# A change to a kernel

A Trainium2 kernel in raw Bass. Each change is traced through the code before it is run; then its result is given, and at the end why.

## The inputs

From the reference program:

~~~python
D_MODEL = 1024
BATCH = 1
SEQ = 1024
DEPTH = 2
DEC_BATCH = 8
DEC_SEQ = 8
PAST_LEN = 4096
PAGE_SIZE = 128
N_META = 16
W_A = D_MODEL // 4
W_B = D_MODEL // 4
W_C = D_MODEL // 2
D_MIX = W_A + W_B + W_C
H_A = 4
BW_A = W_A // H_A
CONV_W = 4
LRU_C = 8.0
HD_B = 64
H_B = W_B // HD_B
LORA_W = 32
LORA_A = 32
GN_EPS = 64e-5
H_C = 8
V_DIM = W_C // H_C
NOPE_DIM = 64
ROPE_DIM = 32
Q_RANK = D_MODEL // 4
KV_RANK = D_MODEL // 4
ROPE_THETA = 10000.0
Q_BLOCK = 128
ATTN_SCALE = (NOPE_DIM + ROPE_DIM) ** -0.5
DN_ALPHA = (2 * DEPTH) ** 0.25
DN_BETA = (8 * DEPTH) ** -0.25
_SEG = (W_A, W_A, W_B, W_B, Q_RANK, KV_RANK, ROPE_DIM, W_C)
D_IN = sum(_SEG)
SPLIT_IDX = tuple(int(i) for i in np.cumsum(_SEG)[:-1])
F32 = jnp.float32
NEG_INF = -1e30
kernel_name = 'hymba_rglru_rwkv7_mla_step'
~~~

The reference program's inputs, by name, type and shape:

~~~text
x_prompt: float32 [1, 1024, 1024]
x_sample: float32 [8, 8, 1024]
cache_ckv: float32 [2, 320, 128, 256]
cache_krope: float32 [2, 320, 128, 32]
state_conv: float32 [2, 8, 3, 256]
state_lru: float32 [2, 8, 256]
state_shift: float32 [2, 8, 256]
state_wkv: float32 [2, 8, 4, 64, 64]
page_table: int32 [8, 32]
meta_tokens: float32 [16, 1024]
w_in: float32 [2, 1024, 2080]
conv_w: float32 [2, 4, 256]
conv_b: float32 [2, 256]
lru_wr: float32 [2, 4, 64, 64]
lru_br: float32 [2, 256]
lru_wi: float32 [2, 4, 64, 64]
lru_bi: float32 [2, 256]
lru_lambda: float32 [2, 256]
rk_mix: float32 [2, 5, 256]
rk_wr: float32 [2, 256, 256]
rk_wk: float32 [2, 256, 256]
rk_wv: float32 [2, 256, 256]
rk_w0: float32 [2, 256]
rk_w1: float32 [2, 256, 32]
rk_w2: float32 [2, 32, 256]
rk_a0: float32 [2, 256]
rk_a1: float32 [2, 256, 32]
rk_a2: float32 [2, 32, 256]
rk_kk: float32 [2, 256]
rk_ka: float32 [2, 256]
rk_rk: float32 [2, 4, 64]
rk_gn_g: float32 [2, 256]
rk_gn_b: float32 [2, 256]
q_norm: float32 [2, 256]
kv_norm: float32 [2, 256]
w_uq: float32 [2, 256, 768]
w_uk: float32 [2, 256, 8, 64]
w_uv: float32 [2, 256, 8, 64]
w_out: float32 [2, 1024, 1024]
ln_g: float32 [2, 1024]
ln_b: float32 [2, 1024]
~~~

## The kernel

This version passes the check below. Parts that the changes do not touch are left out, as marked.

~~~python
from contextlib import ExitStack
import numpy as np
import concourse.bass as bass
from concourse import mybir
F32 = mybir.dt.float32
I32 = mybir.dt.int32
U32 = mybir.dt.uint32
ALU = mybir.AluOpType
ACT = mybir.ActivationFunctionType
AX = mybir.AxisListType.X
P = 128
DEPTH = 2
# ... lines 13 to 16 left out
NB, TS = 8, 8
NS = NB * TS
T = TP + NS
NG = 3
G = T // NG
GP = TP - 2 * G
WA = 256
CW = 4
LRU_C = 8.0
H_B, HD = 4, 64
LORA = 32
GN_EPS = 64e-5
H_C, NOPE, ROPE, VD = 8, 64, 32, 64
R = 256
# ... lines 31 to 35 left out
Z_TILES = ["ua0", "ua1", "kr", "ckv0", "ckv1", "cq0", "cq1", "ub0", "ub1",
# ... lines 37 to 41 left out
CH = 32
RT_P = -(-TP // P)
RT = RT_P + NB * CH // P
RROWS = RT * P
RS0 = RT_P * P
PF = {}
for _n, _w in (("conv_w", 2 * CW), ("conv_b", 2), ("br", 2), ("bi", 2), ("lam", 2), ("mix", 10),
               ("qn", 2), ("kvn", 2)):
    PF[_n] = sum(w for _, w in PF.values()), _w
# ... lines 51 to 54 left out
C_ROPE = C_SQ
C_ROW = C_ROPE + T
C_NEW = C_ROW + RT
C_EPS = C_NEW + NS
C_N = C_EPS + 4
KEYS = 4
def constants():
# ... lines 62 to 76 left out
    inv = np.power(np.float32(10000.0), np.float32(-2.0) * np.arange(half, dtype=np.float32) / np.float32(ROPE))
# ... lines 78 to 92 left out
def carve(work, *shapes):
    at, out = 0, []
    for shape in shapes:
        n = int(np.prod(shape))
        v = work[:, at:at + n]
        at += n
        if len(shape) == 2:
            v = v.rearrange("p (a b) -> p a b", a=shape[0])
        elif len(shape) == 3:
            v = v.rearrange("p (a b c) -> p a b c", a=shape[0], b=shape[1])
        elif len(shape) == 4:
            v = v.rearrange("p (a b c d) -> p a b c d", a=shape[0], b=shape[1], c=shape[2])
        out.append(v)
    assert at <= WORK, at
    return out
def par(m, name, n):
    a = PF[name][0] + n
    return m.pfs[:, a:a + 1]
class Memory:
    pass
def decoder(nc, consts, xT, x_tok, w_z, lru_w, pf, prow, lnrow, sconv, slru, sshift,
# ... lines 114 to 116 left out
    with ctx:
# ... lines 118 to 126 left out
        def sb(name, shape, dt=F32):
            return ctx.enter_context(nc.sbuf_tensor(name, shape, dt))
        m.layer_sems = []
        def sem(name, per_layer=True):
            s = ctx.enter_context(nc.semaphore(name))
            if per_layer:
                m.layer_sems.append(s.num)
            return s
        m.sem = sem
        m.psum = ctx.enter_context(nc.psum_tensor("psum", [P, 8, 512], F32))
        m.bank = [m.psum[:, i, :] for i in range(8)]
        m.const = sb("const_sb", [P, C_N])
        m.mixed = sb("mixed", [P, DK, T])
        m.ub = sb("ub", [P, 2, 1 + RROWS])
# ... lines 141 to 145 left out
        m.pfs = sb("pfs", [P, NPF])
# ... lines 147 to 152 left out
        with nc.Block() as block:
            @block.sync
            def _(sp):
                sp.dma_start(m.const[:, :], m.consts).then_inc(s_const, 16)
# ... lines 157 to 181 left out
def project_block(nc, m):
    sem, layer, const = m.sem, m.layer, m.const
# ... lines 184 to 209 left out
    mixed, ub, ckv, cq, kr = m.mixed, m.ub, m.ckv, m.cq, m.kr
# ... lines 211 to 221 left out
    with nc.Block() as block:
        @block.sync
        def _(sp):
            sp.dma_start(m.pfs[:, :], m.pf[layer]).then_inc(s_par, 16)
# ... lines 226 to 254 left out
        def _(pool):
# ... lines 256 to 258 left out
            for i, x in enumerate((ckv, cq)):
                pool.wait_ge(s_ze, Z_TILES.index(("ckv1", "cq1")[i]) + 1)
                for n in range(NG):
                    if i or n:
                        pool.wait_ge(s_aux, AUX_AT["norm", i] + n)
# ... lines 264 to 273 left out
        def _(pe):
            for job, i in Z_JOBS:
                if job == "z":
# ... lines 277 to 281 left out
                    rows = slice(64, P) if Z_TILES[i] == "kr" else slice(0, P)
# ... lines 283 to 304 left out
        def _(act):
            act.wait_ge(s_par, N_PAR)
            nc.scalar.activation(lam[:, 0, :], m.pfs[:, PF["lam"][0]:PF["lam"][0] + 2], ACT.Abs).then_inc(s_lam, 1)
            act.wait_ge(s_lam, 1)
            nc.scalar.activation(lam[:, 1, :], lam[:, 0, :], ACT.Exp, scale=-1.0).then_inc(s_lam, 1)
            act.wait_ge(s_c8, 1)
            nc.scalar.activation(lam[:, 3, :], lam[:, 2, :], ACT.Ln).then_inc(s_lam, 1)
            for job, i in Z_JOBS:
                name = Z_TILES[i]
                if job == "z":
# ... lines 315 to 317 left out
                    for n in range(NG):
                        src = bank[n][:, 0:G]
# ... lines 320 to 337 left out
                if job == "gate":
                    for n in range(6):
                        act.wait_ge(s_aux, AUX_AT[job, i] + n + 1)
                        nc.scalar.activation((r_sb, i_sb)[n // 3][:, i, span(n % 3)], aux[n % 2][:, 0:G],
                                             ACT.Sigmoid, bias=par(m, ("br", "bi")[n // 3], i)).then_inc(s_auxe, 1)
                if job == "tanh":
                    act.wait_ge(s_c8, 6)
                    act.wait_ge(s_auxe, 12)
                    for b in range(2):
                        nc.scalar.activation(th[:, b, :], r_sb[:, b, :], ACT.Tanh,
                                             scale=c8[:, 1, b:b + 1]).then_inc(s_tanh, 1)
                if job == "exp":
                    act.wait_ge(s_tanh, 2)
                    for b in range(2):
                        nc.scalar.activation(r_sb[:, b, :], r_sb[:, b, :], ACT.Exp,
                                             scale=c8[:, 0, b:b + 1]).then_inc(s_exp, 1)
# ... lines 354 to 357 left out
                if job == "norm":
                    for n in range(NG):
# ... lines 360 to 363 left out
                        nc.scalar.activation(root[:, k % 2, :], aux[(AUX_AT[job, i] + n) % 2][:, 0:G], ACT.Sqrt,
                                             scale=1.0 / R, bias=const[:, C_EPS:C_EPS + 1]).then_inc(s_auxe, 1)
        @block.vector
        def _(dve):
            chain = [0]
            def link(ins):
                chain[0] += 1
                ins.then_inc(s_dve, 1)
                dve.wait_ge(s_dve, chain[0])
            nc.vector.memset(ua[:, :, 0:CX], 0.0)
            dve.wait_ge(s_lam, 2)
            nc.vector.tensor_scalar(lam[:, 2, :], lam[:, 1, :], 1.0, None, ALU.add).then_inc(s_c8, 1)
            dve.wait_ge(s_lam, 3)
            nc.vector.tensor_scalar(lam[:, 4, :], lam[:, 2, :], -1.0, 1e-30, ALU.add, ALU.max).then_inc(s_c8, 1)
# ... lines 378 to 384 left out
            nc.vector.tensor_tensor(lam[:, 7, :], lam[:, 5, :], lam[:, 6, :], ALU.add).then_inc(s_c8, 1)
# ... lines 386 to 404 left out
            nc.vector.tensor_tensor(kr[64:96, :], kr[64:96, :], mixed[64:96, 5, :], ALU.add).then_inc(s_kr, 1)
# ... lines 406 to 411 left out
            def normalise(i):
                x, gain = (ckv, "kvn") if i == 0 else (cq, "qn")
                for n in range(NG):
                    k = NG * i + n
                    dve.wait_ge(s_auxe, AUX_AT["norm", i] + n + 1)
# ... lines 417 to 423 left out
            for b in range(2):
                dve.wait_ge(s_mult, b + 1)
                a, bb = r_sb[:, b, :], i_sb[:, b, :]
# ... lines 427 to 432 left out
                nc.vector.tensor_tensor(smp(bb)[:, :, 0:1], smp(bb)[:, :, 0:1], sl, ALU.add)
                link(nc.vector.memset(first, 0.0))
                link(nc.vector.tensor_tensor_scan(xc[:, b, :], a, bb, 0.0, ALU.mult, ALU.add))
                nc.vector.tensor_copy(hend[:, b, 0:1], xc[:, b, TP - 1:TP])
                nc.vector.tensor_copy(hend[:, b, 1:1 + NB].rearrange("p (s o) -> p s o", o=1),
                                      smp(xc[:, b, :])[:, :, TS - 1:TS]).then_inc(s_h, 1)
            for b in range(2):
# ... lines 440 to 456 stand in the diff
    s_mix = sem("s_mix")
    s_lo1 = sem("s_lo1")
    s_lo1e = sem("s_lo1e")
    s_rkv = sem("s_rkv")
    s_rkve = sem("s_rkve")
    s_lo2 = sem("s_lo2")
    s_lo2e = sem("s_lo2e")
    s_ex = sem("s_ex")
    s_sg = sem("s_sg")
    s_cum = sem("s_cum")
    s_p = sem("s_p2")
    s_ss = sem("s_ss")
    s_rn = sem("s_rn")
    s_km = sem("s_km")
    s_pk = sem("s_pk")
    s_keys = sem("s_keys")
# ... lines 473 to 476 left out
    s_prode = sem("s_prode")
    s_pe = {k: sem("s_pe_" + k) for k in SOLVE}
    s_ev = {k: sem("s_ev_" + k) for k in SOLVE}
    s_z0 = sem("s_z0")
    s_rd = sem("s_rd")
# ... lines 482 to 490 stand in the diff
    s_ofe = sem("s_ofe")
    s_dve = sem("s_dve2")
    s_pool = sem("s_pool2")
# ... lines 494 to 506 stand in the diff
        return x.rearrange("p (o n) -> p o n", o=1).to_broadcast([P, 2, P])
    def heads(x):
        return x.rearrange("p (h j) -> p h j", h=H_B)
    def per_head(x):
        return x.rearrange("p (h o) -> p h o", o=1).to_broadcast([P, H_B, HD])
    def prm(n, k=1):
        return prow[:, n:n + k, :].rearrange("p a b -> p (a b)")
    def head(hf, p):
        return slice((2 * hf + p) * HD, (2 * hf + p + 1) * HD)
    def chunk(t, c):
        return t * (P // CH) + c
    NP_CH = RT_P * P // CH
    def state_in(q):
        return s_run[:, q % 2] if q < NP_CH else s_in[:, q - NP_CH]
    def state_out(q):
        return s_run[:, (q + 1) % 2] if q < NP_CH - 1 else s_out[:, q - NP_CH + 1]
    def run(stages):
        for stage, t, k in RWKV_ORDER:
            if stage in stages:
                stages[stage](t, k)
    with nc.Block() as block:
        @block.sync
        def _(sp):
            for dst, src in ((rkw, m.rk_w), (w1, m.rk_w1), (w2[0:LORA], m.rk_w2), (prow, m.prow), (s_in, m.swkv)):
                sp.dma_start(dst, src[layer]).then_inc(s_ld, 16)
            sp.wait_ge(s_state, RT * P // CH + 1)
            sp.dma_start(m.o_wkv[layer], s_out).then_inc(s_sto, 16)
            sp.wait_ge(s_sto, 16)
        @block.gpsimd
        def _(pool):
            chain = [0]
            def link(ins):
# ... lines 539 to 548 stand in the diff
                link(nc.gpsimd.tensor_tensor(rk, r_sb, km, ALU.mult))
                nc.gpsimd.tensor_tensor(rk, rk, prm(4), ALU.mult)
                nc.gpsimd.tensor_tensor(bh[:, b], bb, dec[:, 3], ALU.mult)
                nc.gpsimd.tensor_tensor(kh[:, b], km, dec[:, 3], ALU.mult)
                nc.gpsimd.tensor_tensor(rt, r_sb, dec[:, 0], ALU.mult).then_inc(s_pk, 1)
            def norm(t, _):
                pool.wait_ge(s_var, t + 1)
# ... lines 556 to 562 stand in the diff
            def proj(t, _):
                pe.wait_ge(s_mix, t + 1)
                if t >= 1:
                    pe.wait_ge(s_fla, t)
                    pe.wait_ge(s_flv, t)
                    pe.wait_ge(s_p, t)
                for i, x in enumerate((1, 4)):
                    for k in range(2):
                        last = nc.tensor.matmul(bank[5][0:LORA, i * P:(i + 1) * P], w1[:, k, i * LORA:(i + 1) * LORA],
                                                xm[:, x, k, :], start=k == 0, stop=k == 1)
# ... lines 573 to 577 left out
                last.then_inc(s_rkv, 1)
            def lora(t, _):
# ... lines 580 to 584 left out
            def decay(t, _):
                pe.wait_ge(s_sg, t + 1)
                pe.wait_ge(s_rkve, t + 1)
# ... lines 588 to 594 left out
            def flip(t, _):
                pe.wait_ge(s_keys, t + 1)
                pe.wait_ge(s_pk, t + 1)
                pe.wait_ge(s_p, t + 1)
                for hf in range(2):
                    for i, x in enumerate((nkt[:, t % 2], rt, bt, kt)):
                        last = nc.tensor.transpose(bank[5 + hf][:, i * P:(i + 1) * P], x[:, hf * P:(hf + 1) * P],
                                                   ident)
                last.then_inc(s_fl, 1)
# ... lines 604 to 611 stand in the diff
                f = fm[:, t % 2, hf]
                for p in range(2):
                    r = slice(64 * p, 64 * p + 64)
                    for i in range(2):
                        last = nc.tensor.matmul(bank[p][:, i * 2 * P:(i + 1) * 2 * P], f[r, (2 + i) * P:(3 + i) * P],
# ... lines 617 to 623 left out
                        last = nc.tensor.matmul(bank[2 + hf][:, p * P:(p + 1) * P], lhs[:, hf, p, :],
                                                rhs[:, hf, p, :], start=True, stop=True)
                    last.then_inc(s_pe[name], 1)
                return stage
            def turn(t, hf):
# ... lines 629 to 640 stand in the diff
                    if zi == 0:
                        pe.wait_ge(s_z0, 2 * t + hf + 1)
                    pe.wait_ge(before, 2 * t + hf + 1)
                    for p in range(2):
                        nc.tensor.transpose(bank[2 + hf][:, p * P:(p + 1) * P], power[:, hf, p, :], ident)
# ... lines 646 to 650 left out
            def inv(t, hf):
                pe.wait_ge(s_ev["n8"], 2 * t + hf + 1)
# ... lines 653 to 655 left out
                last.then_inc(s_pe["inv"], 1)
            def sol(t, hf):
                pe.wait_ge(s_ev["inv"], 2 * t + hf + 1)
# ... lines 659 to 668 left out
            def eys(t, hf):
                pe.wait_ge(s_ev["y"], 2 * t + hf + 1)
                for p in range(2):
                    last = nc.tensor.matmul(out_both(hf, p), net[:, hf, p, :], both(y, hf, p), start=True, stop=True)
                last.then_inc(s_pe["ey"], 1)
            def wus(t, hf):
                pe.wait_ge(s_ev["ey"], 2 * t + hf + 1)
                for p in range(2):
                    last = nc.tensor.matmul(out_both(hf, p), z[:, hf, 3, p * P:(p + 1) * P], both(ey, hf, p),
                                            start=True, stop=True)
                last.then_inc(s_pe["wu"], 1)
            def wts(t, hf):
                pe.wait_ge(s_ev["wu"], 2 * t + hf + 1)
                nc.tensor.transpose(bank[2 + hf][:, 0:P], wu[:, hf, 0, :], ident).then_inc(s_pe["wt"], 1)
            def read(t, c):
# ... lines 684 to 701 stand in the diff
                if q >= 1:
                    pe.wait_ge(s_state, q + 1)
                rows = slice(CH * c, CH * (c + 1))
                for hf in range(2):
                    for p in range(2):
# ... lines 707 to 727 stand in the diff
                 "n2": square("n2", ndt, nd, s_ev["turn"]), "n2t": turn_and_add("n2t", n2, 0, s_ev["n2"]),
                 "n4": square("n4", n2t, n2, s_ev["n2t"]), "n4t": turn_and_add("n4t", n4, 1, s_ev["n4"]),
                 "n8": square("n8", n4t, n4, s_ev["n4t"]), "inv": inv, "y": sol, "ey": eys, "wu": wus, "wt": wts,
                 "read": read, "write": write, "out": out, "gate": gate})
        @block.scalar
        def _(act):
            bank = m.bank
            def proj(t, _):
                act.wait_ge(s_lo1, t + 1)
                nc.scalar.activation(tw[0:LORA, 0, :], bank[5][0:LORA, 0:P], ACT.Tanh)
                nc.scalar.copy(tw[0:LORA, 1, :], bank[5][0:LORA, P:2 * P]).then_inc(s_lo1e, 1)
                act.wait_ge(s_rkv, t + 1)
                if t >= 1:
                    act.wait_ge(s_keys, t)
# ... lines 742 to 758 stand in the diff
            def turn(t, hf):
                act.wait_ge(s_pe["turn"], 2 * t + hf + 1)
                nc.scalar.copy(nd[:, hf].rearrange("p a b -> p (a b)"), bank[2 + hf][:, 0:2 * P])
                nc.scalar.copy(akv[:, hf].rearrange("p a b -> p (a b)"), bank[2 + hf][:, 2 * P:3 * P]) \
                    .then_inc(s_ev["turn"], 1)
            def take(name, to, w=2 * P):
                def stage(t, hf):
                    act.wait_ge(s_pe[name], 2 * t + hf + 1)
# ... lines 767 to 780 stand in the diff
            chain = [0]
            def link(ins):
# ... lines 783 to 799 stand in the diff
            def decay(t, _):
# ... lines 801 to 834 stand in the diff
            def prod(t, hf):
                dve.wait_ge(s_prod, 2 * t + hf + 1)
                ab = m.psum[:, 0:2, 0:P]
                nc.vector.tensor_tensor(ndt[:, hf], ab, halves(sqc(C_MD)), ALU.mult)
# ... lines 839 to 845 stand in the diff
            def turn(t, hf):
                dve.wait_ge(s_prode, 2 * t + hf + 1)
                nc.vector.tensor_tensor(z[:, hf, 0, :].rearrange("p (a n) -> p a n", a=2), ndt[:, hf],
                                        halves(ident), ALU.add).then_inc(s_z0, 1)
            def factor(name, zi, turned, before):
                def stage(t, hf):
# ... lines 852 to 857 left out
                    nc.vector.tensor_tensor(z[:, hf, zi + 1, :], z[:, hf, zi, :], bank[2 + hf][:, at:at + 2 * P],
                                            ALU.add).then_inc(s_ev[name], 1)
                return stage
            def wus(t, hf):
                dve.wait_ge(s_pe["wu"], 2 * t + hf + 1)
                nc.vector.tensor_tensor(wu[:, hf].rearrange("p a b -> p (a b)"), y[:, hf].rearrange("p a b -> p (a b)"),
# ... lines 864 to 870 stand in the diff
                    m.psum[rows, 0:2, 0:P].rearrange("p b (f j) -> p b f j", f=2),
                    wu[rows, :, 1, :].rearrange("p f (b j) -> p b f j", b=2), ALU.add).then_inc(s_u, 1)
            def write(t, c):
                q = chunk(t, c)
# ... lines 875 to 887 stand in the diff
                for h in range(H_B):
# ... lines 889 to 905 stand in the diff
                    nc.vector.tensor_tensor(y_, y_, src[:, :, 0:n], ALU.mult).then_inc(s_ofe, 1)
                else:
                    lo = TP + (t - RT_P) * (P // CH) * TS
                    for k in range(2):
                        y_ = m.mixed[:, 2 + k, lo:lo + P // CH * TS].rearrange("p (s t) -> p s t", t=TS)
                        last = nc.vector.tensor_tensor(
                            y_, y_, src[:, k, :].rearrange("p (s t) -> p s t", t=CH)[:, :, 0:TS], ALU.mult)
# ... lines 913 to 919 stand in the diff
PAIRS = H_C // 2
def prompt_block(nc, m):
    sem, layer, const = m.sem, m.layer, m.const
    s_wt = sem("s_wt")
    s_v = sem("s_v")
# ... lines 925 to 936 left out
    s_p = sem("s_p")
# ... lines 938 to 947 left out
    ident = const[:, 0:P]
# ... lines 949 to 956 left out
    def keys(t):
        lo, n = Q_TILES[t]
        return lo + n
# ... lines 960 to 963 left out
    per_head = sum(n_groups(t) for t in range(n_q))
    def group_at(h, t):
        return h * per_head + sum(n_groups(u) for u in range(t))
    def project(pe, h):
        if h >= 1:
            pe.wait_ge(s_p, n_q * h)
            pe.wait_ge(s_pte, per_head * h)
# ... lines 971 to 987 left out
    def scores(pe, h, t):
# ... lines 989 to 996 left out
        if i >= 2:
            pe.wait_ge(s_p, i - 1)
# ... lines 999 to 1004 left out
    def weigh(pe, h, t):
        i = n_q * h + t
        lo, n = Q_TILES[t]
        pe.wait_ge(s_p, i + 1)
# ... lines 1009 to 1026 left out
    def maxima(dve, link, h, t):
# ... lines 1028 to 1032 left out
        if i >= 2:
            dve.wait_ge(s_p, i - 1)
# ... lines 1035 to 1040 left out
    def finish(dve, link, h, t):
        i = n_q * h + t
        lo, n = Q_TILES[t]
        for g in range(n_groups(t)):
# ... lines 1045 to 1051 left out
            src = m.bank[4 + at % 2][:, 0:c * P].rearrange("p (c n) -> p c n", c=c)
            nc.vector.tensor_copy(dst[0:w, :, 0:n], src[0:w, :, 0:n]).then_inc(s_pte, 1)
        k = len(parts(t))
        if k > 1:
            link(nc.vector.tensor_reduce(sm[0:n, 3:4], rsum[0:n, i % 2, 0:k], AX, ALU.add))
            src = sm[0:n, 3:4]
        else:
            src = rsum[0:n, i % 2, 0:1]
# ... lines 1060 to 1063 left out
    with nc.Block() as block:
# ... lines 1065 to 1097 left out
        def _(act):
            for t, (lo, n) in enumerate(Q_TILES):
                act.wait_ge(s_v, t + 1)
                nc.scalar.copy(val[0:n, t, :], m.bank[6 + t % 2][0:n, :]).then_inc(s_ve, 1)
            for h in range(H_C):
# ... lines 1103 to 1115 left out
                for t in range(n_q):
# ... lines 1117 to 1125 left out
                    last.then_inc(s_p, 1)
# ... lines 1127 to 1129 left out
            def link(ins):
                chain[0] += 1
                ins.then_inc(s_dve, 1)
                dve.wait_ge(s_dve, chain[0])
# ... lines 1134 to 1158 left out
def sample_block(nc, m):
    sem, layer, const = m.sem, m.layer, m.const
# ... lines 1161 to 1191 left out
    ident = const[:, 0:P]
# ... lines 1193 to 1208 left out
        last = nc.tensor.transpose(m.bank[base + 2][:, 0:P], pgr[:, b % 2, g, :], ident)
        last.then_inc(s_kt, 1)
    def scores(pe, b, g):
# ... lines 1212 to 1218 left out
        nc.tensor.matmul(m.bank[6][:, 0:PG * NS], ktr[:, i % 2, :], qrr[:, b, :], start=True, stop=False,
                         skip_group_check=True)
# ... lines 1221 to 1281 left out
    with nc.Block() as block:
# ... lines 1283 to 1334 left out
        def _(act):
            def spread_out(b):
                act.wait_ge(s_mb, b + 1)
                nc.scalar.copy(mbc[:, b % 2, :], m.bank[7][:, 0:NS]).then_inc(s_mbe, 1)
            def probabilities(b):
                act.wait_ge(s_sub, b + 1)
                nc.scalar.activation(st[:, b % 2, :, :], st[:, b % 2, :, :], ACT.Exp, scale=SCALE).then_inc(s_e, 1)
            for i in range(N_G * NB):
# ... lines 1343 to 1348 left out
                nc.scalar.copy(ktr[:, i % 2, :], m.bank[base + 2][:, 0:P]).then_inc(s_ker, 1)
# ... lines 1350 to 1356 left out
        def _(dve):
            chain = [0]
            def link(ins):
                chain[0] += 1
                ins.then_inc(s_dve, 1)
                dve.wait_ge(s_dve, chain[0])
            def by_query(x):
                return x.rearrange("p g q -> p q g")
            def maxima(b):
# ... lines 1366 to 1369 left out
                nc.vector.tensor_tensor(own[0:TS], m.bank[6][0:TS, 0:NS], own[0:TS], ALU.add).then_inc(s_sce, 1)
# ... lines 1371 to 1378 left out
            def subtract(b):
                dve.wait_ge(s_mbe, b + 1)
                nc.vector.tensor_tensor(st[:, b % 2], st[:, b % 2],
                                        mbc[:, b % 2:b % 2 + 1, :].to_broadcast([P, NK, NS]),
                                        ALU.subtract).then_inc(s_sub, 1)
            def sums(b):
                dve.wait_ge(s_e, b + 1)
                nc.vector.tensor_reduce(ssum, by_query(st[:, b % 2]), AX, ALU.add).then_inc(s_sum, 1)
            def latents(b):
                dve.wait_ge(s_ol, b + 1)
                link(nc.vector.reciprocal(linv, m.bank[7][:, 2 * NS:3 * NS]))
                nc.vector.tensor_tensor(olat[:, :, :, q_of(b)], m.bank[7][:, 0:2 * NS]
                                        .rearrange("p (k h t) -> p k h t", k=2, h=H_C),
                                        linv.rearrange("p (o h t) -> p o h t", o=1, h=H_C)
                                        .to_broadcast([P, 2, H_C, TS]), ALU.mult).then_inc(s_ole, 1)
# ... lines 1394 to 1424 left out
def output_block(nc, m):
    sem, layer, const = m.sem, m.layer, m.const
# ... lines 1427 to 1439 left out
    xT, wo, lnr, xin, h, stats, mv = carve(
# ... lines 1441 to 1443 left out
    ident = const[:, 0:P]
# ... lines 1445 to 1449 left out
    with nc.Block() as block:
# ... lines 1451 to 1499 left out
        def _(pool):
            for t, (lo, n) in enumerate(TOK_TILES):
                pool.wait_ge(s_var, t + 1)
                nc.gpsimd.tensor_tensor(mv[0:n, t % 2, 3:4], mv[0:n, t % 2, 2:3],
                                        const[0:n, C_EPS + 1:C_EPS + 2], ALU.pow).then_inc(s_rstd, 1)
# ... lines 1505 to 1510 left out
            def link(ins):
                chain[0] += 1
                ins.then_inc(s_dve, 1)
                dve.wait_ge(s_dve, chain[0])
# ... lines 1515 to 1538 left out
def kernel(**inputs):
# ... lines 1540 to 1550 left out
    def rows(a):
# ... lines 1552 to 1554 left out
    ua, ga, ub, gb, cq, ckv, kr, gc = [_np.arange(a, b) for a, b in zip(seg[:-1], seg[1:])]
    swap = _np.concatenate([_np.arange(ROPE // 2, ROPE), _np.arange(ROPE // 2)])
    cols = _np.concatenate([ua, kr, kr[swap], ckv, cq, ub, ga, gb, gc])
    head = _np.concatenate([_np.arange(NOPE + ROPE), NOPE + swap])
# ... lines 1559 to 1625 left out
~~~

## The check

Each version is built for the chip and then run in the instruction-level simulator with its race detector on. The run must end, and the outputs must be finite and agree with the reference within bounds. A version can fail by a data race, a semaphore race, a deadlock, NaN or inf, wrong values, a read of memory that it has not written, or a refusal by the build. The simulator fills memory that was never written with NaN and refuses most reads of bytes that still belong to an earlier tile. The race detector takes semaphore waits and drains, with what follows from them, as order. Queue order serves between TensorE's matmuls and transposes, except in the row-tile case below; on another engine it does not order a compute instruction's write after an earlier compute instruction's read, whatever the distance. It also counts as data races, when nothing orders them, two engines on one PSUM bank and 32-partition quadrant, reads included; two matmuls from different row tiles of one tiling mode into one bank and quadrant; and two Pool instructions in which different Q7 cores both read or both write the same 16 partitions, the cores being counted from each operand's start partition. A wait on an engine's compute instruction covers its earlier compute instructions. Most reads of SBUF or PSUM bytes last written under another tensor's name are refused, padding included.

## Change 1, to the kernel above

~~~diff
--- before.py
+++ after.py
@@ -440,17 +440,25 @@
                 dve.wait_ge(s_ze, Z_TILES.index("g0") + b + 1)
                 nc.vector.tensor_tensor(mixed[:, b, :], mixed[:, b, :], xc[:, b, :], ALU.mult)
 SOLVE = ["turn", "n2", "n2t", "n4", "n4t", "n8", "inv", "y", "ey", "wu", "wt"]
-BACK = [("prod", 0), ("prod", 1)] + [(s, hf) for s in SOLVE for hf in range(2)] + \
-       [(s, c) for c in range(P // CH) for s in ("read", "write")] + [("out", 0), ("norm", 0), ("gate", 0)]
-FRONT_AFTER = {("prod", 1): "mix", ("turn", 1): "proj", ("n2t", 1): "lora", ("n4t", 1): "decay",
-               ("inv", 1): "keys", ("read", 1): "flip"}
-FRONT = ["mix", "proj", "lora", "decay", "keys", "flip"]
-RWKV_ORDER = [(f, 0, 0) for f in FRONT]
-for _t in range(RT):
-    for _s, _k in BACK:
-        RWKV_ORDER.append((_s, _t, _k))
-        if (_s, _k) in FRONT_AFTER and _t + 1 < RT:
-            RWKV_ORDER.append((FRONT_AFTER[_s, _k], _t + 1, 0))
+BESIDE = {
+    "turn": [("read", -1, 0)],
+    "n2": [("write", -1, 0)],
+    "n2t": [("read", -1, 1), ("lora", 1, 0)],
+    "n4": [("write", -1, 1)],
+    "n4t": [("read", -1, 2), ("decay", 1, 0)],
+    "n8": [("write", -1, 2)],
+    "inv": [("read", -1, 3), ("keys_norm", 1, 0)],
+    "y": [("write", -1, 3), ("out", -1, 0), ("keys_unit", 1, 0)],
+    "ey": [("norm", -1, 0), ("keys_decay", 1, 0)],
+    "wu": [("scale", -1, 0), ("bonus", 1, 0)],
+    "wt": [("mix", 2, 0), ("gate", -1, 0), ("flip", 1, 0)]}
+FRONT = ["mix", "proj", "lora", "decay", "keys_norm", "keys_unit", "keys_decay", "bonus", "flip"]
+RWKV_ORDER = [(f, 0, 0) for f in FRONT] + [("mix", 1, 0)]
+for _t in range(RT + 1):
+    _steps = [("prod", 0, 0), ("proj", 1, 0), ("prod", 0, 1)]
+    for _s in SOLVE:
+        _steps += [(_s, 0, 0), (_s, 0, 1)] + BESIDE[_s]
+    RWKV_ORDER += [(_s, _t + _d, _k) for _s, _d, _k in _steps if 0 <= _t + _d < RT]
 def rwkv_block(nc, m):
     sem, layer, const = m.sem, m.layer, m.const
     s_ld = sem("s_ld2")
@@ -482,9 +490,9 @@
     s_u = sem("s_u")
     s_wr = sem("s_wr")
     s_state = sem("s_state")
-    s_o1 = sem("s_o1")
     s_o2 = sem("s_o2")
     s_var = sem("s_var2")
+    s_cen = sem("s_cen")
     s_gr = sem("s_gr")
     s_on = sem("s_on")
     s_of = sem("s_of")
@@ -494,13 +502,14 @@
     s_sto = sem("s_sto2")
     (rkw, w1, w2, prow, s_in, s_out, s_run, du, xm, tw, r_sb, k_sb, v_sb, wa, sg, logd, dec, kk, sq, ss, bb, km,
      rk, sc4, nkt, bt, kt, rt, bh, kh, bonus, fm, pc, ndt, nd, net, akt, n2, n2t, n4, n4t, n8, z, y, ey, wu, qm,
-     akv, wt, u, o1, ob, stats, mv, on) = carve(
+     akv, wt, u, ob, stats, mv, on) = carve(
         m.work, (2, 3, WA), (2, 2 * LORA), (2, WA), (7, WA), (NB, 2, HD), (1 + NB, 2, HD), (2, 2, HD), (2, P),
-        (5, 2, P), (2, P), (WA,), (WA,), (2, WA), (2 * WA,), (2, WA), (WA,), (4, WA), (WA,), (WA,), (4, 4),
+        (5, 2, P), (2, P), (WA,), (WA,), (3, WA), (2 * WA,), (WA,), (WA,), (4, WA), (WA,), (WA,), (4, 4),
         (WA,), (WA,), (WA,), (2, 4), (2, WA), (WA,), (WA,), (WA,), (2, WA), (2, WA), (2, WA), (2, 2, 4 * P),
-        (2, 2, P // CH), *([(2, 2, P)] * 9), (2, 4, 2 * P), *([(2, 2, P)] * 3), (2, 4, P), (2, 2, HD), (2, P),
-        (2, P), (WA,), (WA,), (4, 6), (4, 4), (WA,))
+        (3, 2, P // CH), *([(2, 2, P)] * 9), (2, 4, 2 * P), *([(2, 2, P)] * 3), (2, 2, 4 * P), (2, 2, HD), (2, P),
+        (2, P), (WA,), (4, 6), (4, 4), (WA,))
     ident = const[:, 0:P]
+    LOGD = 0.5 * float(np.exp(-0.5))
     def sqc(n):
         return const[:, n * P:(n + 1) * P]
     def halves(x):
@@ -539,10 +548,23 @@
                 chain[0] += 1
                 ins.then_inc(s_pool, 1)
                 pool.wait_ge(s_pool, chain[0])
-            def keys(t, _):
+            def mix(t, _):
+                c = t * P
+                now, prev = m.ub[:, :, 1 + c:1 + c + P], m.ub[:, :, c:c + P]
+                if t >= 1:
+                    pool.wait_ge(s_rkv, t)
+                link(nc.gpsimd.tensor_tensor(du, prev, now, ALU.subtract))
+                a = PF["mix"][0]
+                gains = m.pfs[:, a:a + 10].rearrange("p (i k o) -> p i k o", i=5, o=1).to_broadcast([P, 5, 2, P])
+                link(nc.gpsimd.tensor_tensor(xm, du.rearrange("p (o k) n -> p o k n", o=1)
+                                             .to_broadcast([P, 5, 2, P]), gains, ALU.mult))
+                nc.gpsimd.tensor_tensor(xm, xm, now.rearrange("p (o k) n -> p o k n", o=1)
+                                        .to_broadcast([P, 5, 2, P]), ALU.add).then_inc(s_mix, 1)
+            def keys_norm(t, _):
                 pool.wait_ge(s_ss, t + 1)
                 nc.gpsimd.tensor_tensor(ss[:, 1, :], ss[:, 0, :], const[:, C_EPS + 1:C_EPS + 2]
                                         .to_broadcast([P, 4]), ALU.pow).then_inc(s_rn, 1)
+            def keys_decay(t, _):
                 pool.wait_ge(s_km, t + 1)
                 pool.wait_ge(s_p, t + 1)
                 b = t % 2
@@ -556,7 +578,7 @@
                 nc.gpsimd.tensor_tensor(mv[:, :, 3], mv[:, :, 2], const[:, C_EPS + 1:C_EPS + 2]
                                         .to_broadcast([P, 4]), ALU.pow).then_inc(s_gr, 1)
             pool.wait_ge(s_ld, 16 * 5)
-            run({"keys": keys, "norm": norm})
+            run({"mix": mix, "keys_norm": keys_norm, "keys_decay": keys_decay, "norm": norm})
         @block.tensor
         def _(pe):
             bank = m.bank
@@ -604,8 +626,8 @@
             def prod(t, hf):
                 if hf == 0:
                     pe.wait_ge(s_fla, t + 1)
-                    if t >= 1:
-                        pe.wait_ge(s_o1, t)
+                    if t >= 2:
+                        pe.wait_ge(s_ofe, t - 1)
                 else:
                     pe.wait_ge(s_flv, t + 1)
                     pe.wait_ge(s_prode, 2 * t + 1)
@@ -629,12 +651,12 @@
                 n = 2 * t + hf + 1
                 pe.wait_ge(s_prode, n)
                 if t >= 1:
-                    pe.wait_ge(s_on if hf == 0 else s_ofe, t)
+                    pe.wait_ge(s_ev["wt"], 2 * t - 1 + hf)
                 for p in range(2):
                     nc.tensor.transpose(bank[2 + hf][:, p * P:(p + 1) * P], ndt[:, hf, p, :], ident)
                 for p in range(2):
                     last = nc.tensor.matmul(bank[2 + hf][:, 2 * P + p * HD:2 * P + (p + 1) * HD], akt[:, hf, p, :],
-                                            v_sb[:, t % 2, head(hf, p)], start=True, stop=True)
+                                            v_sb[:, t % 3, head(hf, p)], start=True, stop=True)
                 last.then_inc(s_pe["turn"], 1)
             def turn_and_add(name, power, zi, before):
                 def stage(t, hf):
@@ -684,18 +706,23 @@
                 q = chunk(t, c)
                 if c == 0:
                     pe.wait_ge(s_ev["wt"], 2 * t + 2)
-                    pe.wait_ge(s_prode, 2 * t + 2)
-                pe.wait_ge(s_state, q + 1) if q < NP_CH else None
+                    pe.wait_ge(s_prode, 2 * min(t + 2, RT))
+                    if t >= 1:
+                        pe.wait_ge(s_ofe, t)
+                if q < NP_CH:
+                    pe.wait_ge(s_state, q + 1)
                 rows = slice(CH * c, CH * (c + 1))
                 for hf in range(2):
                     for p in range(2):
                         r = slice(64 * p, 64 * p + 64)
                         nc.tensor.matmul(bank[p][rows, hf * HD:(hf + 1) * HD], wt[r, hf, rows], state_in(q)[r, hf, :],
-                                         start=True, stop=True)
+                                         start=hf == 0, stop=True, skip_group_check=True)
                         last = nc.tensor.matmul(bank[p][rows, P + hf * HD:P + (hf + 1) * HD],
                                                 fm[r, t % 2, hf, P + CH * c:P + CH * (c + 1)],
-                                                state_in(q)[r, hf, :], start=True, stop=True)
-                last.then_inc(s_rd, 1)
+                                                state_in(q)[r, hf, :], start=False, stop=False,
+                                                skip_group_check=True)
+                        if hf == 1:
+                            last.then_inc(s_rd, 1)
             def write(t, c):
                 q = chunk(t, c)
                 pe.wait_ge(s_u, q + 1)
@@ -707,21 +734,25 @@
                         out = bank[4][64 * p:64 * p + 64, hf * HD:(hf + 1) * HD]
                         nc.tensor.matmul(out, bh[rows, t % 2, head(hf, p)], u[rows, hf, p * HD:(p + 1) * HD],
                                          start=True, stop=False)
-                        last = nc.tensor.matmul(out, kh[rows, t % 2, head(hf, p)], v_sb[rows, t % 2, head(hf, p)],
+                        last = nc.tensor.matmul(out, kh[rows, t % 2, head(hf, p)], v_sb[rows, t % 3, head(hf, p)],
                                                 start=False, stop=True)
                 last.then_inc(s_wr, 1)
             def out(t, _):
+                pe.wait_ge(s_u, chunk(t, P // CH - 1) + 1)
                 for hf in range(2):
                     for p in range(2):
-                        o = bank[2][:, head(hf, p)]
-                        nc.tensor.matmul(o, qm[:, hf, 2 * p, :], u[:, hf, p * HD:(p + 1) * HD], start=True, stop=False)
-                        last = nc.tensor.matmul(o, qm[:, hf, 2 * p + 1, :], v_sb[:, t % 2, head(hf, p)],
-                                                start=False, stop=True)
+                        o = bank[p][:, P + hf * HD:P + (hf + 1) * HD]
+                        nc.tensor.matmul(o, qm[:, t % 2, hf, 2 * p * P:(2 * p + 1) * P],
+                                         u[:, hf, p * HD:(p + 1) * HD], start=False, stop=False,
+                                         skip_group_check=True)
+                        last = nc.tensor.matmul(o, qm[:, t % 2, hf, (2 * p + 1) * P:(2 * p + 2) * P],
+                                                v_sb[:, t % 3, head(hf, p)],
+                                                start=False, stop=True, skip_group_check=True)
                 last.then_inc(s_o2, 1)
             def gate(t, _):
                 pe.wait_ge(s_on, t + 1)
                 for k in range(2):
-                    last = nc.tensor.transpose(bank[3][:, k * P:(k + 1) * P], on[:, k * P:(k + 1) * P], ident)
+                    last = nc.tensor.transpose(bank[0][:, k * P:(k + 1) * P], on[:, k * P:(k + 1) * P], ident)
                 last.then_inc(s_of, 1)
             pe.wait_ge(s_ld, 16 * 5)
             run({"proj": proj, "lora": lora, "decay": decay, "flip": flip, "prod": prod, "turn": turn,
@@ -742,17 +773,17 @@
                     act.wait_ge(s_pk, t)
                 nc.scalar.copy(r_sb, bank[6][:, 0:WA])
                 nc.scalar.activation(k_sb, bank[6][:, WA:2 * WA], ACT.Copy, scale=const[:, C_ROW + t:C_ROW + t + 1])
-                nc.scalar.copy(v_sb[:, t % 2], bank[7][:, 0:WA]).then_inc(s_rkve, 1)
+                nc.scalar.copy(v_sb[:, t % 3], bank[7][:, 0:WA]).then_inc(s_rkve, 1)
             def lora(t, _):
                 act.wait_ge(s_lo2e, t + 1)
-                nc.scalar.activation(wa, wa, ACT.Exp, scale=-1.0).then_inc(s_ex, 1)
+                nc.scalar.activation(wa, wa, ACT.Tanh, scale=0.5).then_inc(s_ex, 1)
             def decay(t, _):
                 act.wait_ge(s_cum, t + 1)
                 for i, (src, sign) in enumerate(((bank[6][:, 0:WA], -1.0), (bank[6][:, 0:WA], 1.0),
                                                  (bank[6][:, WA:2 * WA], -1.0), (bank[7][:, 0:WA], -1.0))):
-                    nc.scalar.activation(dec[:, i, :], src, ACT.Exp, scale=sign)
-                nc.scalar.activation(pc[:, t % 2], bank[7][:, WA:WA + 8].rearrange("p (k c) -> p k c", k=2), ACT.Exp,
-                                     scale=-1.0).then_inc(s_p, 1)
+                    nc.scalar.activation(dec[:, i, :], src, ACT.Exp, scale=sign * LOGD)
+                nc.scalar.activation(pc[:, t % 3], bank[7][:, WA:WA + 8].rearrange("p (k c) -> p k c", k=2), ACT.Exp,
+                                     scale=-LOGD).then_inc(s_p, 1)
             def flip(t, _):
                 act.wait_ge(s_fl, t + 1)
                 nc.scalar.copy(fm[:, t % 2, 0, :], bank[5]).then_inc(s_fla, 1)
@@ -767,14 +798,9 @@
                     dst = to[:, hf].rearrange("p a b -> p (a b)") if w > P else to[:, hf]
                     nc.scalar.copy(dst, bank[2 + hf][:, 0:w]).then_inc(s_ev[name], 1)
                 return stage
-            def out(t, _):
-                act.wait_ge(s_rd, chunk(t, P // CH - 1) + 1)
-                act.wait_ge(s_u, chunk(t, P // CH - 1) + 1)
-                nc.scalar.copy(o1.rearrange("p (f b j) -> p b f j", f=2, b=2),
-                               m.psum[:, 0:2, P:2 * P].rearrange("p b (f j) -> p b f j", f=2)).then_inc(s_o1, 1)
             run({"proj": proj, "lora": lora, "decay": decay, "flip": flip, "turn": turn, "n2": take("n2", n2),
                  "n4": take("n4", n4), "n8": take("n8", n8), "y": take("y", y), "ey": take("ey", ey),
-                 "wt": take("wt", wt, P), "out": out})
+                 "wt": take("wt", wt, P)})
         @block.vector
         def _(dve):
             bank = m.bank
@@ -783,17 +809,6 @@
                 chain[0] += 1
                 ins.then_inc(s_dve, 1)
                 dve.wait_ge(s_dve, chain[0])
-            def mix(t, _):
-                c = t * P
-                now, prev = m.ub[:, :, 1 + c:1 + c + P], m.ub[:, :, c:c + P]
-                if t >= 1:
-                    dve.wait_ge(s_rkv, t)
-                link(nc.vector.tensor_tensor(du, prev, now, ALU.subtract))
-                for i in range(5):
-                    for k in range(2):
-                        last = nc.vector.scalar_tensor_tensor(xm[:, i, k, :], du[:, k, :], par(m, "mix", 2 * i + k),
-                                                              now[:, k, :], ALU.mult, ALU.add)
-                last.then_inc(s_mix, 1)
             def lora(t, _):
                 dve.wait_ge(s_lo2, t + 1)
                 nc.vector.tensor_tensor(wa, bank[5], prm(0, 2), ALU.add).then_inc(s_lo2e, 1)
@@ -801,34 +816,39 @@
                 dve.wait_ge(s_ex, t + 1)
                 if t >= 1:
                     dve.wait_ge(s_cum, t)
-                link(nc.vector.tensor_scalar(wa, wa, 1.0, None, ALU.add))
-                link(nc.vector.reciprocal(sg.rearrange("p a b -> p (a b)"), wa))
-                nc.vector.tensor_scalar(logd, sg[:, 0], const[:, C_ROW + t:C_ROW + t + 1], float(np.exp(-0.5)),
-                                        ALU.mult, ALU.mult).then_inc(s_sg, 1)
-            def keys(t, _):
-                b = t % 2
+                nc.vector.tensor_scalar(sg, wa[:, WA:2 * WA], 1.0, 0.5, ALU.add, ALU.mult)
+                nc.vector.tensor_scalar(logd, wa[:, 0:WA], 1.0, const[:, C_ROW + t:C_ROW + t + 1],
+                                        ALU.add, ALU.mult).then_inc(s_sg, 1)
+            def keys_norm(t, _):
                 dve.wait_ge(s_rkve, t + 1)
+                dve.wait_ge(s_sg, t + 1)
                 if t >= 1:
                     dve.wait_ge(s_pk, t)
                     dve.wait_ge(s_fl, t)
                 link(nc.vector.tensor_tensor(kk, k_sb, prm(2), ALU.mult))
+                nc.vector.scalar_tensor_tensor(km, sg, -1.0, prm(3), ALU.add, ALU.mult)
                 link(nc.vector.tensor_tensor(sq, kk, kk, ALU.mult))
+                nc.vector.scalar_tensor_tensor(km, km, 1.0, k_sb, ALU.add, ALU.mult)
                 link(nc.vector.tensor_reduce(ss[:, 2, :], heads(sq), AX, ALU.add))
                 nc.vector.tensor_scalar(ss[:, 0, :], ss[:, 2, :], 1e-24, None, ALU.max).then_inc(s_ss, 1)
-                link(nc.vector.scalar_tensor_tensor(km, sg[:, 1], -1.0, prm(3), ALU.add, ALU.mult))
-                link(nc.vector.scalar_tensor_tensor(km, km, 1.0, k_sb, ALU.add, ALU.mult))
+            def keys_unit(t, _):
                 dve.wait_ge(s_rn, t + 1)
                 link(nc.vector.tensor_tensor(heads(kk), heads(kk), per_head(ss[:, 1, :]), ALU.mult))
-                nc.vector.tensor_tensor(bb, kk, sg[:, 1], ALU.mult).then_inc(s_km, 1)
+                nc.vector.tensor_tensor(bb, kk, sg, ALU.mult).then_inc(s_km, 1)
+            def keys_decay(t, _):
                 dve.wait_ge(s_km, t + 1)
                 dve.wait_ge(s_p, t + 1)
-                nc.vector.scalar_tensor_tensor(nkt[:, b], kk, -1.0, dec[:, 2], ALU.mult, ALU.mult)
+                nc.vector.scalar_tensor_tensor(nkt[:, t % 2], kk, -1.0, dec[:, 2], ALU.mult, ALU.mult)
                 nc.vector.tensor_tensor(bt, bb, dec[:, 1], ALU.mult)
                 nc.vector.tensor_tensor(kt, km, dec[:, 1], ALU.mult)
+            def bonus_(t, _):
                 dve.wait_ge(s_pk, t + 1)
                 link(nc.vector.tensor_reduce(sc4[:, 0, :], heads(rk), AX, ALU.add))
-                nc.vector.tensor_tensor(heads(bonus[:, b]), heads(v_sb[:, b]), per_head(sc4[:, 0, :]),
-                                        ALU.mult).then_inc(s_keys, 1)
+                for h in range(H_B):
+                    last = nc.vector.scalar_tensor_tensor(
+                        heads(bonus[:, t % 2])[:, h], heads(v_sb[:, t % 3])[:, h], sc4[:, 0, h:h + 1],
+                        heads(prm(6))[:, h], ALU.mult, ALU.add)
+                last.then_inc(s_keys, 1)
             def flip(t, _):
                 dve.wait_ge(s_fl, t + 1)
                 nc.vector.tensor_copy(fm[:, t % 2, 1, :], bank[6]).then_inc(s_flv, 1)
@@ -839,7 +859,7 @@
                 nc.vector.tensor_tensor(net[:, hf], ab, halves(sqc(C_ME)), ALU.mult)
                 nc.vector.tensor_tensor(akt[:, hf], m.psum[:, 0:2, 2 * P:3 * P], halves(sqc(C_MS)), ALU.mult)
                 nc.vector.tensor_tensor(
-                    qm[:, hf].rearrange("p (b i) n -> p b i n", b=2),
+                    qm[:, t % 2, hf].rearrange("p (b i n) -> p b i n", b=2, i=2),
                     m.psum[:, 0:2, :].rearrange("p b (i e n) -> p b i e n", i=2, e=2)[:, :, :, 1, :],
                     sqc(C_MI).rearrange("p (a o n) -> p a o n", a=1, o=1).to_broadcast([P, 2, 2, P]),
                     ALU.mult).then_inc(s_prode, 1)
@@ -864,7 +884,7 @@
                                         bank[2 + hf][:, 0:2 * P], ALU.add).then_inc(s_ev["wu"], 1)
             def read(t, c):
                 q = chunk(t, c)
-                dve.wait_ge(s_rd, q + 1)
+                dve.wait_ge(s_rd, 2 * (q + 1))
                 rows = slice(CH * c, CH * (c + 1))
                 nc.vector.tensor_tensor(
                     u[rows].rearrange("p f (b j) -> p b f j", b=2),
@@ -875,13 +895,15 @@
                 dve.wait_ge(s_wr, q + 1)
                 for hf in range(2):
                     last = nc.vector.scalar_tensor_tensor(
-                        state_out(q)[:, hf, :], state_in(q)[:, hf, :], pc[:, t % 2, hf, c:c + 1],
+                        state_out(q)[:, hf, :], state_in(q)[:, hf, :], pc[:, t % 3, hf, c:c + 1],
                         bank[4][:, hf * HD:(hf + 1) * HD], ALU.mult, ALU.add)
                 last.then_inc(s_state, 1)
             def norm(t, _):
-                dve.wait_ge(s_o1, t + 1)
                 dve.wait_ge(s_o2, t + 1)
-                link(nc.vector.tensor_tensor(ob, o1, bank[2][:, 0:WA], ALU.add))
+                if t >= 1:
+                    dve.wait_ge(s_on, t)
+                link(nc.vector.tensor_copy(ob.rearrange("p (f b j) -> p b f j", f=2, b=2),
+                                           m.psum[:, 0:2, P:2 * P].rearrange("p b (f j) -> p b f j", f=2)))
                 for h in range(H_B):
                     last = nc.vector.bn_stats(stats[:, h, :], ob[:, h * HD:(h + 1) * HD])
                 link(last)
@@ -889,17 +911,22 @@
                     last = nc.vector.bn_aggr(mv[:, h, 0:2], stats[:, h, :])
                 link(last)
                 nc.vector.tensor_scalar(mv[:, :, 2], mv[:, :, 1], GN_EPS, None, ALU.add).then_inc(s_var, 1)
-                link(nc.vector.tensor_tensor(heads(ob), heads(ob), per_head(mv[:, :, 0]), ALU.subtract))
+                for h in range(H_B):
+                    last = nc.vector.scalar_tensor_tensor(heads(ob)[:, h], heads(ob)[:, h], mv[:, h, 0:1],
+                                                          heads(prm(5))[:, h], ALU.subtract, ALU.mult)
+                last.then_inc(s_cen, 1)
+            def scale(t, _):
+                dve.wait_ge(s_cen, t + 1)
                 dve.wait_ge(s_gr, t + 1)
-                link(nc.vector.tensor_tensor(heads(ob), heads(ob), per_head(mv[:, :, 3]), ALU.mult))
-                link(nc.vector.tensor_tensor(ob, ob, prm(5), ALU.mult))
-                link(nc.vector.tensor_tensor(ob, ob, prm(6), ALU.add))
                 if t >= 1:
                     dve.wait_ge(s_of, t)
-                nc.vector.tensor_tensor(on, ob, bonus[:, t % 2], ALU.add).then_inc(s_on, 1)
+                for h in range(H_B):
+                    last = nc.vector.scalar_tensor_tensor(heads(on)[:, h], heads(ob)[:, h], mv[:, h, 3:4],
+                                                          heads(bonus[:, t % 2])[:, h], ALU.mult, ALU.add)
+                last.then_inc(s_on, 1)
             def gate(t, _):
                 dve.wait_ge(s_of, t + 1)
-                src = bank[3][:, 0:2 * P].rearrange("p (k n) -> p k n", k=2)
+                src = bank[0][:, 0:2 * P].rearrange("p (k n) -> p k n", k=2)
                 if t < RT_P:
                     n = min(P, TP - t * P)
                     y_ = m.mixed[:, 2:4, t * P:t * P + n]
@@ -913,7 +940,8 @@
                     last.then_inc(s_ofe, 1)
             nc.vector.memset(s_run[:, 0], 0.0).then_inc(s_state, 1)
             dve.wait_ge(s_ld, 16 * 5)
-            run({"mix": mix, "lora": lora, "decay": decay, "keys": keys, "flip": flip, "prod": prod, "turn": turn,
+            run({"lora": lora, "decay": decay, "keys_norm": keys_norm, "keys_unit": keys_unit,
+                 "keys_decay": keys_decay, "bonus": bonus_, "flip": flip, "scale": scale, "prod": prod, "turn": turn,
                  "n2t": factor("n2t", 0, n2t, s_z0), "n4t": factor("n4t", 1, n4t, s_ev["n2t"]), "inv": factor("inv", 2, None, s_ev["n4t"]),
                  "wu": wus, "read": read, "write": write, "norm": norm, "gate": gate})
 Q_TILES = [(t * P, min(P, TP - t * P)) for t in range(RT_P)]
~~~

### Trace

1. Hunks in order.
 - Schedule: `BESIDE` places tile t-1's read/write/out/norm/scale/gate and tile t+1's front beside tile t's solve; `range(RT + 1)`.
 - Semaphores: `s_o1` removed, `s_cen` added.
 - Carve: `v_sb` and `pc` get 3 slots, `qm` 2, `sg` one half, `o1` goes; `LOGD` added.
 - Pool: takes `mix`; keys split into `keys_norm` and `keys_decay`.
 - TensorE: new waits in `prod`, `turn`, `read`, `out`; `out` accumulates into banks 0/1; `gate` uses bank 0; `s_rd` counts two per chunk.
 - ScalarE: Tanh replaces Exp, scales by `LOGD`, `out` removed.
 - VectorE: `mix` removed, sigmoid rewritten, keys in four parts, norm split into `norm` and `scale`.

2. Does the order hold a backward wait? Every engine walks the same list. Start: fronts of tile 0 and `mix` 1. `mix` 1 waits `s_rkv` 1, from proj 0. Iteration t: proj t+1 needs mix t+1 (iteration t-1), flip t and decay t, all earlier; ScalarE proj t+1 needs `s_keys` t+1, from bonus t. `mix` t+2 needs `s_rkv` t+2, from proj t+1 in the same iteration. `prod` t needs `s_ofe` t-1, which is gate t-2, run in iteration t-1. `read` of tile t needs `s_prode` 2·min(t+2, RT): prod t+1 precedes it. Last trip, t=RT=11 (RT_P=9 plus 2): only tile 10's tail remains, wanting 22, which prod 10 supplies. Scale, gate, out and norm look only at earlier stages. No cycle appears.

3. Carve: names and shapes pair up in order (nine 512-float buffers from `ndt` to `n8`, then `z`, `y`, `ey`, `wu`, `qm`). Change in floats: v_sb +256, sg -256, pc +8, qm +1024, o1 -256, net +776, or 3,104 bytes; the total is 29,272 floats. `WORK` stands in omitted lines, so this limit cannot be checked.

4. Slot reuse.
 - `pc[(t+1)%3]` was tile t-2's, whose writes ended in iteration t-1; ScalarE reaches it through `s_cum`, PE, `s_sg`, VectorE.
 - `v_sb[(t+1)%3]`: last readers out/write of t-2 precede proj t+1 on PE, waited by `s_rkv`; bonus is covered by `s_keys`.
 - `qm[t%2]`: out t-2 precedes prod t, and VectorE waits `s_prod`.
 - `fm[(t+1)%2]`: read (t-1, 3) at "inv" precedes flip t+1 at "wt"; `s_fl` orders the copies.

5. `bh` and `kh` keep two slots, though tile t+1 now writes while tile t-1 was being read. Pool `keys_decay` t+1 waits `s_km` t+2. That is raised by VectorE keys_unit t+1, listed after `("write", -1, 3)`, where VectorE does `dve.wait_ge(s_wr, q + 1)`. So the matmuls reading the old slot finished first.

6. `bonus` has two slots too: scale t-1 reads slot (t+1)%2, and bonus t+1 writes it next on the same engine. Queue order alone is insufficient. The `link(nc.vector.tensor_reduce(sc4...` between them waits for an instruction after scale, covering scale's reads.

7. `wu`: VectorE read (t-1, 3) reads it, then wus t writes it. `s_u` → PE write (t-1, 3) → later PE wus → `s_pe["wu"]` is the chain. `wt`: PE read (t-1, 3) precedes wts t, whose completion ScalarE awaits. `u`: read t on PE waits `s_ofe` t, behind out t-1.

8. Do the accumulation bits survive? Per the Trainium skill's PSUM page, a start clears the bits of the whole bank on the written 32-partition quadrants. For chunk c, bank p, hf=0: `start=hf == 0` clears quadrant c and writes columns 0:64. Columns 128:192, 64:128 and 192:256 then find clear bits and overwrite. Chunks 1 to 3 clear only their own quadrants. `out` with start=False adds to columns 128:256 over all four quadrants, whose bits are set. Nothing else starts in banks 0/1 meanwhile: proj, lora, decay and flip use 5 to 7, solve 2 and 3, write 4.

9. Row tiles: read uses rows 64p into bank p, so each bank has one row tile. Both p at hf=1 increment `s_rd`, and VectorE waits 2(q+1). Could a later chunk's increment satisfy it? For q≥36 read has no state wait, but PE write q waits `s_u` q+1 before read q+1. No. The 128-row `out` waits `s_u` for the fourth chunk, ordering it after those row tiles and VectorE's reads.

10. Bank hazards: norm copies banks 0/1 after `s_o2`; gate transposes into bank 0 after `s_on`, later than that copy. prod 1 has no `s_ofe` wait, but turn (0,1) already waited `s_prode` 2. turn t on bank 2+hf waits `s_ev["wt"]` 2t-1+hf, the last reader of that bank.

11. Pool mix: `du` and the product are linked, the final add reads linked data, and `xm` reuse waits `s_rkv`. All operands start at partition 0, so cores keep their own partitions. Shapes are [P,5,2,P]; gains merge to ten by P. `pfs` and `ub` come from the preceding block.

12. VectorE read-after-write: first `km` is unlinked, but the `sq` link follows before the second `km`; keys_unit's link covers that one. `s_sg` is waited before `sg` is read. norm waits `s_on` t before overwriting `ob`; scale waits `s_cen` and `s_gr`, and `s_of` before `on`. `mv` column 3 is rewritten by Pool only after the next `s_var`.

13. Arithmetic: sigmoid(x) = 0.5(1+tanh(x/2)). `sg` takes the second half of `wa`, as `sg[:, 1]` did. `logd` lacks 0.5·exp(-0.5), which `LOGD` restores in all four exponentials and `pc`. Norm: (ob-mean)·prm5·rstd + (bonus+prm6) equals the old sum. `qm` index (2p+i)·P matches its b, i, n layout.

14. No fault was found. The riskiest access is `out` adding onto the read results in banks 0/1; `start=hf == 0` and `pe.wait_ge(s_u, chunk(t, P // CH - 1) + 1)` close it. What stays open is the unseen `WORK` and omitted waits. The forecast is a pass.

Verdict before the run: it passes the check (chance of passing: 82 in 100).

### Result

The version passed the check.

## Why change 1 passed

A near version failed with a data race:

~~~text
PsumBankConflict: PSUM bank conflict (core 0): DVE READ(psum) and the earlier PE WRITE(psum) both use PSUM bank 0, partitions 0-31, and nothing orders them: the earlier instruction is PE instruction #2179 and engine DVE is only synchronized with PE instructions through #2173.
Prior Instruction I-3554 :  PE Matmult out=[dt.float32@psum_set+192:[[4096, 32], [1, 64]]] in=[dt.float32@work_set+4544:[[31800, 64], [1, 64]], dt.float32@work_set+16280:[[31800, 64], [1, 32]]] start_tensor_calc=False stop_tensor_calc=False tile_size=(64, 32) tile_position=(0, 0)  update:S[s_rd]++1
[cut]
~~~

From that version to this one:

~~~diff
--- before.py
+++ after.py
@@ -708,4 +708,6 @@
                     pe.wait_ge(s_ev["wt"], 2 * t + 2)
                     pe.wait_ge(s_prode, 2 * min(t + 2, RT))
+                    if t >= 1:
+                        pe.wait_ge(s_ofe, t)
                 if q < NP_CH:
                     pe.wait_ge(s_state, q + 1)
~~~

The easiest place to break was bank 0 between two tiles. `gate` now transposes into `bank[0]`, and VectorE reads it back there, while the next tile's `read` matmuls write the same bank. TensorE issues `gate` for tile t-1 at the end of one trip and `read` (t, 0) early in the next. On most trips `prod`, with `pe.wait_ge(s_ofe, t - 1)`, stands between them. On the last trip, `_t = RT`, there is no `prod`; only `if t >= 1: pe.wait_ge(s_ofe, t)` in `read` holds TensorE until VectorE has finished gating.

The near version lacks exactly those lines, and its message fits tile 10. `work_set+4544` is `s_in` (from 3968) plus 576: sequence 4, `hf` = 1. That is q = 40, chunk 0 of tile 10. `work_set+16280` is `fm` (from 15640) plus 640: slot 0, `hf` = 1, column P. The output `psum_set+192` is bank 0, P + HD. The reader is not named in the printed part, but the added wait is on `s_ofe`, which only VectorE's `gate` raises. #2179 is the sixth matmul of `read` (10, 0), so #2173 fits the last transpose of tile 9's `gate`, the one that raises `s_of`: the reader is VectorE's `gate` of tile 9.

The rule, that two engines on one bank and 32-partition quadrant must be ordered, comes from the check and the message. The Trainium skill's PSUM page makes it a real collision on the chip (not run).

The trace in hindsight. The forecast was right. No single step decided it: step 10 came closest, but it left a gap. It orders norm's copy before `gate`'s transposes, yet never tests VectorE's `gate` read of bank 0 against the next tile's `read` matmuls, the pair that broke the near version. Step 7 cites the deciding wait, "read t on PE waits `s_ofe` t", but only for `u`. Step 2 notes the last trip without `prod`, but not what that removes.

Recounts agree: +776 floats, 3,104 bytes, total 29,272, and 22 for `s_prode`. Step 3's open doubt about `WORK` is settled by the pass; the message's row stride of 31800 floats also exceeds 29,272. Step 14 left the omitted waits open; the run passed with them.

To carry over. When a pipelined schedule moves a PSUM result into a bank that another stage reuses, check the reader against the next writer on the drain trip too, where a stage whose wait covered the pair may be absent.
